# A change to a kernel

A Trainium2 kernel in raw Bass. Each change is traced through the code before it is run; then its result is given, and at the end why.

## The inputs

From the reference program:

~~~python
D_MODEL = 1024
BATCH = 1
SEQ = 256
DEPTH = 1
DEC_BATCH = 8
DEC_SEQ = 1
PAST_LEN = 2048
PAGE_SIZE = 128
N_MEM = 256
CHUNK = 128
A_GROUPS = 4
A_GROUP_DIM = 128
A_WIDTH = A_GROUPS * A_GROUP_DIM
B_PAIRS = ((128, 1), (512, 4), (2048, 16))
B_HEADS_PER_GROUP = 4
B_HEADS = B_HEADS_PER_GROUP * len(B_PAIRS)
B_HEAD_DIM = 64
B_WIDTH = B_HEADS * B_HEAD_DIM
B_OUT = B_HEADS_PER_GROUP * B_HEAD_DIM
BAND_BLOCK = 128
C_HEADS = 4
C_HEAD_DIM = 128
C_WIDTH = C_HEADS * C_HEAD_DIM
N_BRANCH = 3
REL_BUCKETS = 32
REL_MAX_DIST = 2048
N_EXPERTS = 32
TOP_K = 4
D_FF = D_MODEL
SWIGLU_LIMIT = 7.0
SWIGLU_ALPHA = 1.702
MOE_BLOCK = 128
EPS = 1e-6
NEG_INF = -1e30
IN_SPLITS = (B_WIDTH, 2 * B_WIDTH, 3 * B_WIDTH, 3 * B_WIDTH + A_WIDTH, 3 * B_WIDTH + 2 * A_WIDTH, 3 * B_WIDTH + 2 * A_WIDTH + C_WIDTH)
IN_WIDTH = 3 * B_WIDTH + 2 * A_WIDTH + C_WIDTH + N_BRANCH * D_MODEL
kernel_name = 'hybrid_gmlp_dilated_moe_step'
~~~

The reference program's inputs, by name, type and shape:

~~~text
x_prompt: float32 [1, 256, 1024]
x_sample: float32 [8, 1, 1024]
cache_win0_kv: float32 [1, 8, 128, 2, 4, 64]
cache_win1_kv: float32 [1, 8, 512, 2, 4, 64]
cache_win2_kv: float32 [1, 8, 2048, 2, 4, 64]
cache_mem_kv: float32 [1, 8, 256, 2, 4, 128]
mem_prompt: float32 [1, 256, 1024]
rel_bias: float32 [32, 12]
norm_mix: float32 [1, 1024]
norm_mem: float32 [1, 1024]
w_in: float32 [1, 1024, 6912]
ln_v_g: float32 [1, 512]
ln_v_b: float32 [1, 512]
w_spatial: float32 [1, 4, 128, 128]
b_spatial: float32 [1, 4, 128]
w_mem_kv: float32 [1, 1024, 1024]
w_branch_a: float32 [1, 512, 1024]
w_branch_b: float32 [1, 256, 1024]
w_branch_c: float32 [1, 512, 1024]
w_out: float32 [1, 1024, 1024]
norm_ffn: float32 [1, 1024]
w_router: float32 [1, 1024, 32]
b_router: float32 [1, 32]
w_gate_up: float32 [1, 32, 1024, 2048]
b_gate_up: float32 [1, 32, 2048]
w_down: float32 [1, 32, 1024, 1024]
b_down: float32 [1, 32, 1024]
norm_final: float32 [1024]
~~~

## The kernel

This version passes the check below. Parts that the changes do not touch are left out, as marked.

~~~python
import math
from contextlib import ExitStack
import concourse.bass as bass
import numpy as np
from concourse import mybir
F32 = mybir.dt.float32
BF16 = mybir.dt.bfloat16
I32 = mybir.dt.int32
U32 = mybir.dt.uint32
ALU = mybir.AluOpType
ACT = mybir.ActivationFunctionType
AX = mybir.AxisListType
P = 128
D = 1024
KD = D // P
SEQ = 256
NS = 8
NT = SEQ + NS
TILES = ((0, 128), (128, 128), (256, NS))
PAIRS = ((128, 1), (512, 4), (2048, 16))
NG = len(PAIRS)
HPG = 4
NH = NG * HPG
HD = 64
BW = NH * HD
REL_BUCKETS = 32
REL_MAX_DIST = 2048
AG = 4
NM = 256
CH = 4
CD = 128
E = 32
TOPK = 4
EPS = 1e-6
NEG = -1e30
LIMIT = 7.0
ALPHA = 1.702
C_SCALE = 1.0 / math.sqrt(CD)
B_SCALE = 1.0 / math.sqrt(HD)
SLOTS = 64
PASSES = -(-NT // SLOTS)
CHUNKS = KD + KD // 2
USED = CHUNKS - 2
PAIRED = KD // 2
PARTS = 3
HANK = 384
QO, KO, VO, UO, ZO, CO, GO = 0, BW, 2 * BW, 3 * BW, 3 * BW + 512, 3 * BW + 1024, 3 * BW + 1536
def t5_bucket(dist):
    dist = np.maximum(np.asarray(dist), 0)
    exact = REL_BUCKETS // 2
    ratio = np.log(np.maximum(dist, exact) / exact) / math.log(REL_MAX_DIST / exact)
    large = np.minimum(exact + (ratio * (REL_BUCKETS - exact)).astype(np.int32), REL_BUCKETS - 1)
    return np.where(dist < exact, dist, large).astype(np.int32)
# ... lines 54 to 76 left out
    def cols(w, a, b):
        return w[0, :, a:b].rearrange("(k p) c -> p k c", p=P)
    def whole(w, p):
        return w[0].rearrange("(k p) c -> p k c", p=p)
    out = [("memk", cols(w_mem_kv, 0, 512)), ("memv", cols(w_mem_kv, 512, 1024))]
    out += [("in0", cols(w_in, 0, 512)), ("in1", cols(w_in, 512, 1024)), ("in2", cols(w_in, 1024, 1536))]
    out += [("v0", cols(w_in, VO, VO + 512)), ("v1", cols(w_in, VO + 512, VO + 768))]
    out += [("qc", cols(w_in, CO, CO + 512)), ("zv", cols(w_in, ZO, ZO + 512)), ("zu", cols(w_in, UO, UO + 512))]
    for n, (i, w, p) in {"a": (0, w_branch_a, P), "c": (2, w_branch_c, P), "b": (1, w_branch_b, HD)}.items():
        g = GO + i * D
        out += [("g" + n + "0", cols(w_in, g, g + 512)), ("w" + n, whole(w, p)), ("g" + n + "1", cols(w_in, g + 512, g + D))]
    out += [("o0", cols(w_out, 0, 512)), ("o1", cols(w_out, 512, 1024))]
    return out
def schedule():
    s = [("vec",), ("wsp",)] + [("rel", g) for g in range(NG)] + [("sbias",)]
    s += [("memT", k) for k in range(KD)] + [("kc", h) for h in range(CH)] + [("xT", k) for k in range(KD)]
    s += [("vc", t) for t in range(2)] + [("kct", t) for t in range(2)]
    s += [("q", m) for m in range(6)] + [("k", m) for m in range(6)]
    s += [("v", t, 0) for t in range(3)] + [("v", t, 1) for t in range(3)]
    s += [("kt", t, n) for t in range(3) for n in range(2)] + [("qc", m) for m in range(4)]
    s += [("qs", 0), ("qs", 1), ("qcs",), ("vts",), ("selfb",)]
    big = [("zv", t) for t in range(3)] + [("zu", m) for m in range(4)]
    for b in range(NS):
        if b == 3:
            s += [("norm_v",)]
        s += [("sk", b, 0), ("sk", b, 1), ("skc", b)]
        if b < len(big):
            s += [big[b]]
    s += [("vat",), ("sp", 0), ("sp", 1), ("sp", 2), ("sp", 3), ("slog",)]
    units = [("C", h, t) for t in range(2) for h in range(CH)] + [("B", h, t) for t in range(2) for h in range(HPG)]
    for n in range(len(units) + 2):
        if n < len(units):
            s += [("score", n, units[n])]
        if n < 16:
            s += [("p" if n % 2 == 0 else "g", "a", n // 2)]
        if 1 <= n <= len(units):
            s += [("turn", n - 1, units[n - 1])]
        if n >= 2:
            s += [("mix", n - 2, units[n - 2])]
        if n == 4:
            s += [("ssum",)]
    for b in range(NS):
        s += [("sv", b)]
    for br in "cb":
        if br == "b":
            s += [("bias",)]
        for m in range(KD):
            s += [("p", br, m), ("g", br, m)]
    s += [("wos", 0), ("wos", 1), ("wo", 0, 0), ("woz", 0), ("wo", 0, 1), ("woz", 1), ("scale", 0), ("hi", 2), ("hi", 0)]
    s += [("wo", 1, 0), ("xt", 2, 0), ("xt", 0, 0), ("rest", 2), ("wo", 1, 1), ("xt", 0, 1), ("xt", 1, 0), ("scale", 1), ("xt", 1, 1)]
    s += [("rest", 0), ("hi", 1), ("lo", 2), ("rt",), ("rest", 1), ("lg",), ("top",), ("lo", 0), ("lo", 1), ("pos",)]
    return s
ROTATING = {"vec", "wsp", "rel", "sbias", "memT", "kc", "xT", "vc", "kct", "q", "k", "v", "kt", "qc", "qs", "qcs", "vts",
            "selfb", "sk", "skc", "zv", "zu", "vat", "sp", "p", "g", "ssum", "sv", "wos", "wo", "woz", "xt", "rt", "lg", "pos"}
LAST_USE = {("kc", 3): 0, ("vc", 1): 1, ("q", 3): 2, ("k", 1): 3, ("k", 5): 4, ("v", 2, 0): 5, ("v", 2, 1): 6, ("qc", 3): 7,
# ... lines 132 to 138 left out
NORMED = {2: 0, 0: 1, 1: 2}
ROWS_DONE = {("wo", 0, 0): 1, ("woz", 0): 2, ("wo", 0, 1): 3, ("woz", 1): 4, ("wo", 1, 0): 5, ("wo", 1, 1): 6}
def build(nc, I, C, O):
# ... lines 142 to 147 left out
    with ExitStack() as ctx:
        def sb(name, shape, dt=F32):
            return ctx.enter_context(nc.sbuf_tensor(name, shape, dt))
        def sem(name):
            return ctx.enter_context(nc.semaphore(name))
# ... lines 153 to 155 left out
        def block_view(name, p=P):
            n = block_at[name] % 4
            k = blocks[block_at[name]][1].shape[1]
            c = blocks[block_at[name]][1].shape[2]
            return ring[0:p, n * 4096:n * 4096 + k * c].rearrange("p (k c) -> p k c", k=k)
        def chunk_slot(k):
            return k if k < 4 else 4 + (k - 2) % 8
        def chunk_view(k):
            n = chunk_slot(k)
            return weights_at[:, n * 2048:(n + 1) * 2048]
# ... lines 166 to 169 left out
        mem_tok = scratch[:, 3584:3584 + 2048].rearrange("p (t c) -> p t c", t=2)
# ... lines 171 to 174 left out
        memT = merged[:, :, 0:NM]
        x1 = sb("x1", [P, 3, D])
# ... lines 177 to 183 left out
        kc = sb("kc", [P, CH * NM + 2 * 1024])
# ... lines 185 to 190 left out
        lnw = bT_all[:, 0:1024].rearrange("p (a c) -> p a c", a=2)
# ... lines 192 to 195 left out
        ident, triu, before, flip, valid = (sq[:, 0:P], sq[:, P:2 * P], sq[:, 2 * P:3 * P], sq[:, 3 * P:4 * P],
                                            sq[:, 4 * P:4 * P + 3])
        ones = sb("ones", [P, P])
        wspT = sb("wspT", [P, AG, P])
        wsp = sb("wsp", [P, AG, P])
        bsp = sb("bsp", [P, AG, P])
        w00 = sb("w00", [P, AG])
        vecr = sb("vecr", [3 * KD, P])
        vec = sb("vec", [P, 3 * KD])
        g_mix, g_mem, g_ffn = vec[:, 0:KD], vec[:, KD:2 * KD], vec[:, 2 * KD:3 * KD]
        rel = sb("rel", [REL_BUCKETS + 1, NH])
        selh = va[0:REL_BUCKETS + 1, :, :].rearrange("p t c -> p (t c)")[:, 0:NG * HANK].rearrange("p (g x) -> p g x", g=NG)
        pair = sb("pair", [P, 2 * NT])
        sels = pair[0:REL_BUCKETS, 0:(NG + 1) * P].rearrange("p (g x) -> p g x", g=NG + 1)
        hrow = scratch[0:HPG, 6656:6656 + NG * HANK].rearrange("p (g x) -> p g x", g=NG)
        stat = sb("stat", [P, 40])
# ... lines 212 to 215 left out
        sbias = sb("sbias", [P, 2 * NH])
# ... lines 217 to 228 left out
        wr = sb("wr", [P, KD, E])
        br = sb("br", [P, E])
# ... lines 231 to 250 left out
        small = uT[:, :, :].rearrange("p a b -> p (a b)")
# ... lines 252 to 269 left out
        psum = ctx.enter_context(nc.psum_tensor("psum", [P, 8 * 512], F32))
        bank = [psum[:, n * 512:(n + 1) * 512] for n in range(4)]
        wide = [psum[:, (4 + 2 * n) * 512:(6 + 2 * n) * 512] for n in range(2)]
        p_h, p_hT, p_y, p_x = psum[:, 0:1024], psum[:, 1024:2048].rearrange("p (k s) -> p k s", k=KD), wide[0][:, 0:512], wide[0][:, 512:1024]
        p_a = [[psum[:, n * 512:n * 512 + NT] for n in pair_of] for pair_of in ((2, 3), (6, 7))]
        p_gT = wide[1][:, 0:NT]
        square_out = (wide[1], bT_all, wide[0])
        rel_rows = nc.dram_tensor("rel_rows", [NG, HPG, HANK], F32)
        s_sq, s_vecr, s_wsp, s_rel, s_sels, s_lnw, s_bsp, s_w00 = (sem("in_" + n) for n in (
            "square", "vectors", "wsp", "rel", "sample", "lnw", "bsp", "w00"))
        s_router_in, s_gfin_in, s_brow_in, s_grow_in = sem("in_router"), sem("in_gfin"), sem("in_brow"), sem("in_g_ffn_row")
        s_mem_in, s_x_in, s_xagain = sem("in_mem"), sem("in_x"), sem("in_x_again")
        s_block_in = [sem(f"block_in{n}") for n in range(4)]
        s_chunk_in = [sem(f"chunk_in{n}") for n in range(CHUNKS)]
        s_used = sem("chunks_used")
        s_job = sem("job_done")
        s_taken = [sem(f"taken{n}") for n in range(3)]
        s_done = {n: sem("ready_" + n) for n in (
            "ones", "vec", "wspT", "rel_aug", "hrow", "sbias", "xn", "memn", "memT", "xT", "kcT", "kvc", "q", "k", "v", "ktok", "qc",
            "qs", "vts", "sdiag", "selfb", "sk", "va", "vraw", "uT", "aT", "sexp", "sprob", "parmax", "bs", "cs", "th", "merged",
            "masks", "posm", "bexp", "lgs")}
# ... lines 291 to 296 left out
        s_ss, s_ms, s_rt, s_rs = sem("sum_squares"), sem("mean_square"), sem("root"), sem("inv_root")
# ... lines 298 to 306 left out
        s_acczero = sem("acc_zeroed")
        s_iota = sem("iota")
        s_finj, s_fin, s_finT = sem("final_turned"), sem("final_rows"), sem("final_added")
        def taken(eng, *s):
            eng.wait_ge(s_taken[job[s] % 3], job[s] // 3 + 1)
        block = ctx.enter_context(nc.Block())
        @block.sync
        def _(sp):
            with nc.allow_non_contiguous_dma(reason="small vectors"):
                sp.dma_start(mem_tok, I["mem_prompt"][0].rearrange("(t p) c -> p t c", p=P)).then_inc(s_mem_in, 16)
                sp.dma_start(x1[:, 0:2, :], I["x_prompt"][0].rearrange("(t p) c -> p t c", p=P)).then_inc(s_x_in, 16)
                sp.dma_start(x1[0:NS, 2, :], I["x_sample"][:, 0, :]).then_inc(s_x_in, 16)
            copies = []
            for b in range(NS):
                copies.append((2, slice(b, b + 1)))
                if b == 3:
                    copies.append((1, slice(0, 4)))
            copies += [(1, slice(4, 8)), (0, slice(0, 8))]
            def shift(g, bs):
                w = PAIRS[g][0]
                src = caches[g][0, bs, 1:w].rearrange("b w a h c -> b (w a h c)")
                dst = O[6 + g][0, bs, 0:w - 1].rearrange("b w a h c -> b (w a h c)")
                sp.dma_start(dst, src).then_inc(s_copy, 16)
            for n, (name, src) in enumerate(blocks):
                if n >= 4:
                    sp.wait_ge(s_job, last_job[n - 4])
                sp.dma_start(block_view(name, src.shape[0]), src).then_inc(s_block_in[n % 4], 16)
                if n == 0:
                    sp.wait_ge(s_vecr, 48)
                    sp.wait_ge(s_wsp, 16)
                    sp.wait_ge(s_rel, 32)
                    sp.wait_ge(s_sels, 16)
                if 10 <= n and copies:
                    shift(*copies.pop(0))
                if name == "gc1":
                    sp.wait_ge(s_mixed, 2 * (CH + HPG))
                    sp.dma_start(x1[:, 0:2, :], I["x_prompt"][0].rearrange("(t p) c -> p t c", p=P)).then_inc(s_xagain, 16)
                    sp.dma_start(x1[0:NS, 2, :], I["x_sample"][:, 0, :]).then_inc(s_xagain, 16)
                    sp.wait_ge(s_kvcout, 16)
                    sp.dma_start(brow, I["b_gate_up"][0]).then_inc(s_brow_in, 16)
                    sp.dma_start(g_row, I["norm_ffn"].to_broadcast([P, D])).then_inc(s_grow_in, 16)
            for c in copies:
                shift(*c)
            def chunk(e, k):
                s = chunk_slot(k)
                if k < KD:
                    src = I["w_gate_up"][0, e, k * P:(k + 1) * P, :]
                    dst = chunk_view(k)
                else:
                    r = (k - KD) * 2 * P
                    src = I["w_down"][0, e, r:r + 2 * P, :].rearrange("(p j) c -> p j c", p=P)
                    dst = chunk_view(k).rearrange("p (j c) -> p j c", j=2)
                sp.dma_start(dst, src).then_inc(s_chunk_in[s], 16)
            def chunk_dyn(e, k):
                s = chunk_slot(k)
                if k < KD:
                    src = I["w_gate_up"][0, bass.ds(e, 1), k * P:(k + 1) * P, :].rearrange("e p c -> p (e c)")
                    dst = chunk_view(k)
                else:
                    r = (k - KD) * 2 * P
                    src = I["w_down"][0, bass.ds(e, 1), r:r + 2 * P, :].rearrange("e (p j) c -> p (e j) c", p=P)
                    dst = chunk_view(k).rearrange("p (j c) -> p j c", j=2)
                sp.dma_start(dst, src).then_inc(s_chunk_in[s], 16)
            for k in range(CHUNKS):
                if k < 4:
                    sp.wait_ge(s_mixed, 2 * (CH + HPG))
                    taken(sp, "sv", NS - 1)
                else:
                    sp.wait_ge(s_job, last_job[{6: 17, 8: 18, 10: 19, 4: 20}[chunk_slot(k) // 2 * 2]])
                chunk(0, k)
            def one_expert(n33, n32, e):
                for k in range(CHUNKS):
                    if k == CHUNKS - 1:
                        sp.wait_ge(s_y, n33 + 1)
                    elif k == KD - 1:
                        sp.wait_ge(s_gu, n32 * 2)
                    elif k < KD:
                        sp.wait_ge(s_used, n32 * USED + (k + 1 - USED))
                    else:
                        sp.wait_ge(s_used, n32 * USED + (k - USED))
                    chunk_dyn(e, k)
# ... lines 388 to 395 left out
            sp.wait_ge(s_fin, 1)
            sp.dma_start(O[0][0, 0:P], x1[:, 0, :]).then_inc(s_out, 16)
            sp.wait_ge(s_fin, 2)
            sp.dma_start(O[0][0, P:2 * P], x1[:, 1, :]).then_inc(s_out, 16)
            sp.wait_ge(s_fin, 3)
            sp.dma_start(O[1][:, 0, :], x1[0:NS, 2, :]).then_inc(s_out, 16)
            sp.wait_ge(s_out, 48)
            sp.wait_ge(s_copy, 16 * 11)
        @block.gpsimd
        def _(pool):
            nc.gpsimd.iota(iota[:], [[1, SLOTS * PASSES]], base=1, channel_multiplier=0,
                           allow_small_or_imprecise_dtypes=True).then_inc(s_iota, 1)
            taken(pool, "rel", NG - 1)
            pool.dma_start(rel_rows[:].rearrange("g h x -> h g x"), hrow).then_inc(s_hstore, 16)
            pool.wait_ge(s_hstore, 16)
            src = bass.AP(rel_rows, 0, [[1, P], [HANK, NH], [1, 2 * P]])
            taken(pool, "xT", KD - 1)
            pool.dma_start(hank, src).then_inc(s_hank, 16)
            def stream(n):
                b, a = n % NS, n // NS
                if n >= 2:
                    pool.wait_ge(s_kv_used, n - 1)
                for g, (w, dil) in enumerate(PAIRS):
                    src = caches[g][0, b, :, a].rearrange("(j r) h c -> j r (h c)", r=dil)[:, 0, :]
                    pool.dma_start(kv_b[n % 2][:, g, :], src).then_inc(s_kvin[n % 2], 16)
                src = I["cache_mem_kv"][0, b, :, a].rearrange("(t p) h c -> p t (h c)", p=P)
                pool.dma_start(kv_c[n % 2], src).then_inc(s_kvin[n % 2], 16)
            stream(0)
            stream(1)
            taken(pool, "kct", 1)
            dst = O[5][0, 0].rearrange("(t p) a h c -> p t (a h c)", p=P)
            pool.dma_start(dst, kvc).then_inc(s_kvcout, 16)
            taken(pool, "v", 2, 1)
            taken(pool, "kt", 2, 1)
            for a, rows in ((0, k_tok), (1, v_tok)):
                for g, (w, _) in enumerate(PAIRS):
                    c = slice(g * 256, (g + 1) * 256)
                    first = 0 if w >= SEQ else 1
                    dst = O[2 + g][0, 0, :, a].rearrange("(t p) h c -> p t (h c)", p=P)
                    pool.dma_start(dst, rows[:, first:2, c]).then_inc(s_kvout, 16)
                    pool.dma_start(O[6 + g][0, :, w - 1, a].rearrange("b h c -> b (h c)"), rows[0:NS, 2, c]).then_inc(s_kvout, 16)
            for n in range(2, NS + 2):
                stream(n)
            pool.wait_ge(s_done["va"], 1)
            pool.dma_start(O[9][0, :, 0].rearrange("b g c -> b (g c)"), va[0:NS, 2, :]).then_inc(s_vaout, 16)
            pool.wait_ge(s_done["lgs"], 1)
            nc.gpsimd.partition_all_reduce(smax[:], samp[:], P, bass.bass_isa.ReduceOp.max).then_inc(s_done["parmax"], 1)
            for n in range(NS + 2, 2 * NS):
                stream(n)
            pool.wait_ge(s_job, job[("rt",)] + 1)
            nc.gpsimd.memset(y_tok, 0.0).then_inc(s_yzero, 1)
            nc.gpsimd.memset(acc[:], 0.0).then_inc(s_acczero, 1)
            pool.wait_ge(s_yzero, 1)
            pool.dma_start(y_upper[0:E, :], I["b_down"][0, :, 0:512]).then_inc(s_bdown, 16)
            pool.dma_start(y_lower[0:E, :], I["b_down"][0, :, 512:1024]).then_inc(s_bdown, 16)
            pool.wait_ge(s_kvcout, 16)
            pool.wait_ge(s_kvout, 16 * 12)
            pool.wait_ge(s_vaout, 16)
        @block.tensor
        def _(pe):
            def mm(out, lhsT, rhs, start=True, stop=True, **kw):
                return nc.tensor.matmul(out, lhsT, rhs, start=start, stop=stop, **kw)
            def turn(out, in_, n):
                return nc.tensor.transpose(out, in_, ident[0:n, 0:n])
            landed = set()
            def weights(name):
                n = block_at[name]
                if name not in landed:
                    pe.wait_ge(s_block_in[n % 4], 16 * (n // 4 + 1))
                    landed.add(name)
                return block_view(name, blocks[n][1].shape[0])
            def wide_tile(out, w, m, rhs, kn=KD):
                for k in range(kn):
                    last = mm(out, w[:, k, m * P:(m + 1) * P], rhs[:, k, :], k == 0, k == kn - 1)
                return last
            def row_tile(out, lhs, w, t, n):
                t0, tn = TILES[t]
                for k in range(KD):
                    last = mm(out[0:tn, 0:n], lhs[:, k, t0:t0 + tn], w[:, k, 0:n], k == 0, k == KD - 1)
                return last
            pe.wait_ge(s_sq, 16)
            pe.wait_ge(s_done["ones"], 2)
            for s in steps:
# ... lines 479 to 484 left out
                if kind == "vec":
                    pe.wait_ge(s_vecr, 48)
                    last = turn(o[:, 0:3 * KD], vecr[:], 3 * KD)
                elif kind == "wsp":
                    pe.wait_ge(s_wsp, 16)
                    for g in range(AG):
                        last = turn(o[:, g * P:(g + 1) * P], wsp[:, g, :], P)
                elif kind == "rel":
                    g, = a
                    pe.wait_ge(s_rel, 32)
                    last = mm(o[0:HPG, 0:HANK], rel[:, g * HPG:(g + 1) * HPG], selh[:, g, :])
                elif kind == "sbias":
                    pe.wait_ge(s_sels, 16)
                    for g in range(NG):
                        h4 = slice(g * HPG, (g + 1) * HPG)
# ... lines 500 to 506 left out
                elif kind == "xT":
                    k, = a
                    pe.wait_ge(s_done["xn"], 1)
                    for t, (t0, tn) in enumerate(TILES):
                        last = turn(o[:, t0:t0 + tn], x1[0:tn, t, k * P:(k + 1) * P], tn)
# ... lines 512 to 671 left out
                elif kind == "rt":
                    pe.wait_ge(s_router_in, 32)
                    for x in (("xt", 2, 0), ("xt", 0, 0), ("xt", 0, 1), ("xt", 1, 0), ("xt", 1, 1)):
                        taken(pe, *x)
# ... lines 676 to 692 left out
            def gather(count):
                pe.wait_ge(s_p, count)
                for k in range(KD):
                    ks, out = slice(k * P, (k + 1) * P), p_x[:, k * SLOTS:(k + 1) * SLOTS]
                    for t in range(2):
                        for n in range(PARTS):
                            mm(out, xparts[:, n, t, ks], sel_p[:, t, :], t + n == 0, False)
                    last = mm(out, xparts[0:PARTS * E, 0, 2, ks], sel_p[0:PARTS * E, 2, :], False, True)
                last.then_inc(s_gath, 1)
            def scatter(n33, j):
                if j >= 2:
                    pe.wait_ge(s_acc, n33 * KD + 2 * (j - 1))
                cs = slice(j * P, (j + 1) * P)
                mm(p_a[j % 2][0], y_upper[:, cs], gT[0:SLOTS, :])
                mm(p_a[j % 2][1], y_lower[:, cs], gT[SLOTS:2 * SLOTS, :]).then_inc(s_scat, 1)
            def turn_gates():
                for t, (t0, tn) in enumerate(TILES):
                    last = turn(p_gT[:, t0:t0 + tn], sel_g[0:tn, t, :], tn)
                last.then_inc(s_gturn, 1)
            def column_pair(out, stationary, left, right, first, final):
                mm(out[0:SLOTS], stationary, left, first, final, skip_group_check=True)
                return mm(out[SLOTS:2 * SLOTS], stationary, right, first, final, skip_group_check=True)
# ... lines 715 to 790 left out
        def _(dve):
            done = [0]
            def seq(ins):
                done[0] += 1
                ins.then_inc(s_dve, 1)
                dve.wait_ge(s_dve, done[0])
            def rms_scale(r, n, count):
                dve.wait_ge(s_ss, count)
                nc.vector.tensor_scalar(r, r, 1.0 / n, EPS, ALU.mult, ALU.add).then_inc(s_ms, 1)
            V = nc.vector
            V.memset(ones[:], 1.0).then_inc(s_done["ones"], 1)
            seq(V.memset(stat[:], 1.0))
            V.memset(rel[REL_BUCKETS:REL_BUCKETS + 1, :], 1.0).then_inc(s_done["ones"], 1)
            rms_scale(stat[:, 0:2], D, 2)
            dve.wait_ge(s_rt, 1)
            seq(V.reciprocal(stat[:, 0:2], stat[:, 0:2]))
            for t in range(2):
                ins = V.tensor_scalar(mem_tok[:, t, :], mem_tok[:, t, :], stat[:, t:t + 1], None, ALU.mult)
                if t == 0:
                    seq(ins)
            ins.then_inc(s_done["memn"], 1)
            rms_scale(stat[:, 2:5], D, 5)
            dve.wait_ge(s_rt, 2)
            seq(V.reciprocal(stat[:, 2:5], stat[:, 2:5]))
            for t, (_, tn) in enumerate(TILES):
                ins = V.tensor_scalar(x1[0:tn, t, :], x1[0:tn, t, :], stat[0:tn, 2 + t:3 + t], None, ALU.mult)
                if t < 2:
                    seq(ins)
            ins.then_inc(s_done["xn"], 1)
            for s in steps:
                kind, a = s[0], s[1:]
                if kind in ROTATING:
                    n = job[s]
                    o = bank[n % 3]
                    free = s_taken[n % 3]
                    def ready(n=n):
                        dve.wait_ge(s_job, n + 1)
                    def own(n=n):
                        dve.wait_ge(s_taken[n % 3], n // 3 + 1)
                if kind == "vec":
                    ready()
                    V.tensor_copy(vec[:], o[:, 0:3 * KD]).then_inc(free, 1)
                    own()
                elif kind == "wsp":
                    ready()
                    V.tensor_tensor(wspT[:], o.rearrange("p (g i) -> p g i", g=AG),
                                        triu.unsqueeze(1).to_broadcast([P, AG, P]), ALU.mult).then_inc(free, 1)
                elif kind == "sbias":
                    ready()
                    V.tensor_copy(sbias[:], o[:, 0:2 * NH]).then_inc(free, 1)
                    own()
                elif kind == "memT":
                    k, = a
                    ready()
                    V.tensor_scalar(memT[:, k, :], o[:, 0:NM], g_mem[:, k:k + 1], None, ALU.mult).then_inc(free, 1)
                elif kind == "xT":
                    k, = a
                    ready()
                    V.tensor_scalar(hT[:, k, :], o[:, 0:NT], g_mix[:, k:k + 1], None, ALU.mult).then_inc(free, 1)
                elif kind == "q":
                    ready()
                    V.tensor_scalar(qT[:, a[0], :], o[:, 0:NT], B_SCALE, None, ALU.mult).then_inc(free, 1)
                elif kind == "kt":
                    t, n2 = a
                    tn = TILES[t][1]
# ... lines 856 to 897 left out
                elif kind == "norm_v":
# ... lines 899 to 903 left out
                    dve.sem_inc(s_ms, 1)
                    dve.wait_ge(s_rt, 3)
                    seq(V.reciprocal(stat[:, 8:11], stat[:, 8:11]))
                    dve.wait_ge(s_lnw, 32)
                    for t, (_, tn) in enumerate(TILES):
                        v = va[0:tn, t, :]
# ... lines 910 to 913 left out
                elif kind == "vat":
                    dve.wait_ge(s_bsp, 16)
                    dve.wait_ge(s_w00, 16)
                    taken(dve, "zu", AG - 1)
                    ready()
                    t3 = tmp[0][:, 0:AG * NS].rearrange("p (g b) -> p g b", g=AG)
                    V.tensor_tensor(t3, o[:, 0:AG * NS].rearrange("p (g b) -> p g b", g=AG),
                                        w00[:].unsqueeze(2).to_broadcast([P, AG, NS]), ALU.mult).then_inc(free, 1)
                    own()
                    seq(V.tensor_tensor(t3, t3, bsp[:, :, 0:1].to_broadcast([P, AG, NS]), ALU.add))
                    V.tensor_tensor(uT[:, :, SEQ:NT], uT[:, :, SEQ:NT], t3, ALU.mult).then_inc(s_done["aT"], 1)
                elif kind == "sp":
# ... lines 926 to 928 left out
                    V.tensor_tensor(t2, o[:, 0:SEQ].rearrange("p (t i) -> p t i", t=2),
                                        bsp[:, g, :].unsqueeze(1).to_broadcast([P, 2, P]), ALU.add).then_inc(free, 1)
                    own()
                    seq(V.tensor_tensor(uT[:, g, 0:SEQ], uT[:, g, 0:SEQ], tmp[1][:, 0:SEQ], ALU.mult))
# ... lines 933 to 954 left out
                elif kind == "ssum":
                    ready()
                    seq(V.tensor_tensor(smax[:, 0:NS * NH], o[:, 0:NS * NH], sself[:], ALU.add))
                    V.tensor_copy(smax[:, NS * NH:], o[:, NS * NH:NS * (NH + 2 * CH)]).then_inc(free, 1)
                    own()
                    t3 = stot[:, 0:NS * HPG].rearrange("p (b h) -> p b h", b=NS)
# ... lines 961 to 974 left out
                elif kind == "sv":
                    b, = a
                    ready()
                    seq(V.tensor_tensor(bT[:, :, SEQ + b:SEQ + b + 1], o[0:HD, 0:HPG].unsqueeze(2), vself[:, :, b:b + 1], ALU.add))
                    V.tensor_copy(qcT[:, :, SEQ + b:SEQ + b + 1], o[:, HPG:HPG + CH].unsqueeze(2)).then_inc(free, 1)
                    dve.sem_inc(s_kv_used, 1)
                elif kind == "score":
# ... lines 982 to 984 left out
                    if what == "C":
                        seq(V.tensor_reduce(m, wide[0][:, 0:NM], AX.X, ALU.max))
                        V.tensor_scalar(m, m, -C_SCALE, None, ALU.mult).then_inc(s_max, 1)
                    else:
                        nk = (t + 1) * P
                        src = wide[0][:, 0:768].rearrange("p (g k) -> p g k", g=NG)[:, :, 0:nk]
                        seq(V.tensor_reduce(m, src, AX.XY, ALU.max))
                        V.tensor_scalar(m, m, -1.0, None, ALU.mult).then_inc(s_max, 1)
                    dve.wait_ge(s_exp, n2 + 1)
                    r = stat[:, 18 + n2 % 2:19 + n2 % 2]
# ... lines 995 to 1040 left out
                elif kind == "scale":
# ... lines 1042 to 1044 left out
                    seq(V.tensor_tensor(stat[:, cs], stat[:, cs.start + 8:cs.stop + 8], stat[:, cs.start + 11:cs.stop + 11], ALU.add))
                    V.tensor_scalar(stat[:, cs], stat[:, cs], 1.0 / D, EPS, ALU.mult, ALU.add).then_inc(s_ms, 1)
                    dve.wait_ge(s_rt, 4 + g)
                    V.reciprocal(stat[:, cs], stat[:, cs]).then_inc(s_scale, 1)
                elif kind == "rest":
                    t, = a
# ... lines 1051 to 1073 left out
                elif kind == "lg":
                    ready()
                    dve.wait_ge(s_router_in, 32)
                    dve.wait_ge(s_scale, 2)
                    for t, (_, tn) in enumerate(TILES):
                        ins = V.scalar_tensor_tensor(lg[0:tn, t, :], o[0:tn, t * E:(t + 1) * E], stat[0:tn, 24 + NORMED[t]:25 + NORMED[t]],
                                                     br[0:tn, :], ALU.mult, ALU.add)
                        if t < 2:
                            seq(ins)
                    ins.then_inc(free, 1)
                    own()
                elif kind == "top":
# ... lines 1086 to 1101 left out
            def count_over():
                n = job[("pos",)]
                seq(V.tensor_reduce(most, bank[n % 3][0:1, 3 * E:4 * E], AX.X, ALU.max))
                V.tensor_copy(over[:], most).then_inc(s_taken[n % 3], 1)
                dve.wait_ge(s_taken[n % 3], n // 3 + 1)
                dve.sem_inc(s_done["posm"], 1)
            def gate_weights():
                dve.wait_ge(s_texp, 1)
                seq(V.tensor_tensor(gw, ex, msk, ALU.mult))
                seq(V.tensor_reduce(gsum, gw, AX.X, ALU.add))
                seq(V.reciprocal(gsum, gsum))
                seq(V.tensor_tensor(gw, gw, gsum.unsqueeze(2).to_broadcast([P, 3, E]), ALU.mult))
                seq(V.tensor_scalar(gws[:], gw, 1.0 / ALPHA, None, ALU.mult))
                seq(V.memset(sel_b, 0.0))
                gate_slots = sel_g.rearrange("p t (a z e) -> p t a z e", a=2, z=2)
                seq(V.memset(sel_g, 0.0))
                V.tensor_copy(gate_slots[:, :, :, 0, :], gw.unsqueeze(2).to_broadcast([P, 3, 2, E])).then_inc(s_pg, 1)
            def select_p(b, e):
                first = iota[:, b * SLOTS:(b + 1) * SLOTS] if isinstance(b, int) else iota[:, bass.ds(b * SLOTS, SLOTS)]
                place = posm[:, :, e:e + 1] if isinstance(e, int) else posm[:, :, bass.ds(e, 1)]
                V.tensor_tensor(sel_p, first.unsqueeze(1).to_broadcast([P, 3, SLOTS]), place.to_broadcast([P, 3, SLOTS]),
                                ALU.is_equal).then_inc(s_p, 1)
            def add_up(n33, j):
                dve.wait_ge(s_scat, n33 * PAIRED + (j + 1))
                for c, part in ((j, 0), (PAIRED + j, 1)):
                    V.tensor_tensor(acc[:, c, :], p_a[j % 2][part], acc[:, c, :], ALU.add).then_inc(s_acc, 1)
# ... lines 1128 to 1168 left out
            for t, (_, tn) in enumerate(TILES):
                dve.wait_ge(s_finj, t + 1)
                V.tensor_tensor(x1[0:tn, t, :], x1[0:tn, t, :], wide[t % 2][0:tn, :], ALU.add).then_inc(s_finT, 1)
            rms_scale(stat[:, 28:31], D, 14)
            dve.wait_ge(s_rt, 6)
            seq(V.reciprocal(stat[:, 28:31], stat[:, 28:31]))
            dve.wait_ge(s_gfin_in, 16)
# ... lines 1176 to 1179 left out
        def _(act):
            A = nc.scalar
            done = [0]
            def seq(ins):
                done[0] += 1
                ins.then_inc(s_act, 1)
                act.wait_ge(s_act, done[0])
            with nc.allow_non_contiguous_dma(reason="small vectors"):
                act.dma_start(sq[:], C["square"]).then_inc(s_sq, 16)
                for n, name in enumerate(("norm_mix", "norm_mem", "norm_ffn")):
                    act.dma_start(vecr[n * KD:(n + 1) * KD, :], I[name][0].rearrange("(k p) -> k p", p=P)).then_inc(s_vecr, 16)
                act.dma_start(wsp[:], I["w_spatial"][0].rearrange("g i j -> i g j")).then_inc(s_wsp, 16)
                act.dma_start(rel[0:REL_BUCKETS, :], I["rel_bias"]).then_inc(s_rel, 16)
                act.dma_start(selh.rearrange("p g x -> p (g x)"), C["hankel"]).then_inc(s_rel, 16)
                act.dma_start(sels.rearrange("p g x -> p (g x)"), C["sample"]).then_inc(s_sels, 16)
                act.dma_start(lnw[:, 0, :], I["ln_v_g"].to_broadcast([P, 512])).then_inc(s_lnw, 16)
                act.dma_start(lnw[:, 1, :], I["ln_v_b"].to_broadcast([P, 512])).then_inc(s_lnw, 16)
                act.dma_start(bsp[:].rearrange("p g i -> p (g i)"),
                              I["b_spatial"].rearrange("d g i -> d (g i)").to_broadcast([P, AG * P])).then_inc(s_bsp, 16)
                act.dma_start(w00[:], I["w_spatial"][:, :, 0, 0].to_broadcast([P, AG])).then_inc(s_w00, 16)
                act.dma_start(wr[:], I["w_router"][0].rearrange("(k p) e -> p k e", p=P)).then_inc(s_router_in, 16)
                act.dma_start(br[:], I["b_router"].to_broadcast([P, E])).then_inc(s_router_in, 16)
            def squares(dst, src, junk):
                A.activation(junk, src, ACT.Square, accum_out=dst).then_inc(s_ss, 1)
            junk = merged[:, :, :].rearrange("p a b -> p (a b)")
            act.wait_ge(s_dve, 1)
            act.wait_ge(s_mem_in, 16)
            for t in range(2):
                squares(stat[:, t:t + 1], mem_tok[:, t, :], junk[:, t * D:(t + 1) * D])
            act.wait_ge(s_ms, 1)
            A.activation(stat[:, 0:2], stat[:, 0:2], ACT.Sqrt).then_inc(s_rt, 1)
            act.wait_ge(s_x_in, 32)
            junk2 = qk[:, :, :].rearrange("p a b -> p (a b)")
            for t, (_, tn) in enumerate(TILES):
                squares(stat[0:tn, 2 + t:3 + t], x1[0:tn, t, :], junk2[0:tn, t * D:(t + 1) * D])
            act.wait_ge(s_ms, 2)
            A.activation(stat[:, 2:5], stat[:, 2:5], ACT.Sqrt).then_inc(s_rt, 1)
            for s in steps:
                kind, a = s[0], s[1:]
                if kind in ROTATING:
                    n = job[s]
                    o = bank[n % 3]
                    free = s_taken[n % 3]
                    def take(out, in_, name, n=n, free=free):
                        act.wait_ge(s_job, n + 1)
                        A.copy(out, in_).then_inc(free, 1)
                if kind == "rel":
                    take(hrow[:, a[0], :], o[0:HPG, 0:HANK], "hrow")
                elif kind == "kc":
                    take(kcT[:, a[0], :], o[:, 0:NM], "kcT")
                elif kind == "vc":
                    take(kvc[:, a[0], 512:1024], o, "kvc")
                elif kind == "kct":
                    take(kvc[:, a[0], 0:512], o, "kvc")
                elif kind == "k":
                    take(kT[:, a[0], :], o[:, 0:NT], "k")
# ... lines 1236 to 1247 left out
                elif kind == "norm_v":
                    act.wait_ge(s_ms, 3)
                    A.activation(stat[:, 8:11], stat[:, 8:11], ACT.Sqrt).then_inc(s_rt, 1)
                elif kind == "slog":
                    act.wait_ge(s_done["lgs"], 2)
# ... lines 1253 to 1298 left out
                elif kind == "scale":
                    g, = a
                    cs = slice(24, 26) if g == 0 else slice(26, 27)
                    act.wait_ge(s_ms, 4 + g)
                    A.activation(stat[:, cs], stat[:, cs], ACT.Sqrt).then_inc(s_rt, 1)
                elif kind == "hi":
                    t, = a
# ... lines 1306 to 1331 left out
            def take_x(n33):
                act.wait_ge(s_gath, n33 + 1)
                A.copy(xg, p_x.rearrange("p (k s) -> p k s", k=KD)).then_inc(s_xf, 1)
            def take_gates(n32):
                act.wait_ge(s_gturn, n32 + 1)
                A.copy(gT, p_gT).then_inc(s_gT, 1)
# ... lines 1338 to 1359 left out
            for t, (_, tn) in enumerate(TILES):
                act.wait_ge(s_finT, t + 1)
                squares(stat[0:tn, 28 + t:29 + t], x1[0:tn, t, :], xr[0:tn, t, :])
            act.wait_ge(s_ms, 6)
            A.activation(stat[:, 28:31], stat[:, 28:31], ACT.Sqrt).then_inc(s_rt, 1)
_INS = ["x_prompt", "x_sample", "cache_win0_kv", "cache_win1_kv", "cache_win2_kv", "cache_mem_kv", "mem_prompt", "rel_bias", "norm_mix",
        "norm_mem", "w_in", "ln_v_g", "ln_v_b", "w_spatial", "b_spatial", "w_mem_kv", "w_branch_a", "w_branch_b", "w_branch_c", "w_out",
        "norm_ffn", "w_router", "b_router", "w_gate_up", "b_gate_up", "w_down", "b_down", "norm_final"]
_OUTS = [(1, SEQ, D), (NS, 1, D), (1, 1, 128, 2, HPG, HD), (1, 1, 256, 2, HPG, HD), (1, 1, 256, 2, HPG, HD), (1, 1, NM, 2, CH, CD),
         (1, NS, 128, 2, HPG, HD), (1, NS, 512, 2, HPG, HD), (1, NS, 2048, 2, HPG, HD), (1, NS, 1, AG, 128)]
def kernel(**inputs):
# ... lines 1371 to 1373 left out
    arrays, ins, consts = {}, {}, {}
    for name in _INS:
        a = np.ascontiguousarray(inputs[name])
        arrays[f"in_{name}"] = a
        ins[name] = nc.dram_tensor(f"in_{name}", a.shape, mybir.dt.from_np(a.dtype), kind="ExternalInput").ap()
    for name, a in shape_constants().items():
        arrays[f"const_{name}"] = a
        consts[name] = nc.dram_tensor(f"const_{name}", a.shape, F32, kind="ExternalInput").ap()
    outs = [nc.dram_tensor(f"out_{i}", shape, F32, kind="ExternalOutput").ap() for i, shape in enumerate(_OUTS)]
# ... lines 1383 to 1386 left out
~~~

## The check

Each version is built for the chip and then run in the instruction-level simulator with its race detector on. The run must end, and the outputs must be finite and agree with the reference within bounds. A version can fail by a data race, a semaphore race, a deadlock, NaN or inf, wrong values, a read of memory that it has not written, or a refusal by the build. The simulator fills memory that was never written with NaN and refuses most reads of bytes that still belong to an earlier tile.

## Change 1, to the kernel above

~~~diff
--- before.py
+++ after.py
@@ -88,10 +88,9 @@
     out += [("o0", cols(w_out, 0, 512)), ("o1", cols(w_out, 512, 1024))]
     return out
 def schedule():
-    s = [("vec",), ("wsp",)] + [("rel", g) for g in range(NG)] + [("sbias",)]
-    s += [("memT", k) for k in range(KD)] + [("kc", h) for h in range(CH)] + [("xT", k) for k in range(KD)]
+    s = [("vec",)] + [("memT", k) for k in range(KD)] + [("xn",)] + [("kc", h) for h in range(CH)] + [("xT", k) for k in range(KD)]
     s += [("vc", t) for t in range(2)] + [("kct", t) for t in range(2)]
-    s += [("q", m) for m in range(6)] + [("k", m) for m in range(6)]
+    s += [("q", m) for m in range(6)] + [("rel", g) for g in range(NG)] + [("sbias",), ("wsp",)] + [("k", m) for m in range(6)]
     s += [("v", t, 0) for t in range(3)] + [("v", t, 1) for t in range(3)]
     s += [("kt", t, n) for t in range(3) for n in range(2)] + [("qc", m) for m in range(4)]
     s += [("qs", 0), ("qs", 1), ("qcs",), ("vts",), ("selfb",)]
@@ -313,7 +312,8 @@
         @block.sync
         def _(sp):
             with nc.allow_non_contiguous_dma(reason="small vectors"):
-                sp.dma_start(mem_tok, I["mem_prompt"][0].rearrange("(t p) c -> p t c", p=P)).then_inc(s_mem_in, 16)
+                for t in range(2):
+                    sp.dma_start(mem_tok[:, t, :], I["mem_prompt"][0, t * P:(t + 1) * P, :]).then_inc(s_mem_in, 16)
                 sp.dma_start(x1[:, 0:2, :], I["x_prompt"][0].rearrange("(t p) c -> p t c", p=P)).then_inc(s_x_in, 16)
                 sp.dma_start(x1[0:NS, 2, :], I["x_sample"][:, 0, :]).then_inc(s_x_in, 16)
             copies = []
@@ -331,11 +331,6 @@
                 if n >= 4:
                     sp.wait_ge(s_job, last_job[n - 4])
                 sp.dma_start(block_view(name, src.shape[0]), src).then_inc(s_block_in[n % 4], 16)
-                if n == 0:
-                    sp.wait_ge(s_vecr, 48)
-                    sp.wait_ge(s_wsp, 16)
-                    sp.wait_ge(s_rel, 32)
-                    sp.wait_ge(s_sels, 16)
                 if 10 <= n and copies:
                     shift(*copies.pop(0))
                 if name == "gc1":
@@ -405,6 +400,19 @@
         def _(pool):
             nc.gpsimd.iota(iota[:], [[1, SLOTS * PASSES]], base=1, channel_multiplier=0,
                            allow_small_or_imprecise_dtypes=True).then_inc(s_iota, 1)
+            pool.wait_ge(s_x_in, 32)
+            with nc.allow_non_contiguous_dma(reason="small vectors"):
+                pool.dma_start(wsp[:], I["w_spatial"][0].rearrange("g i j -> i g j")).then_inc(s_wsp, 16)
+                pool.dma_start(rel[0:REL_BUCKETS, :], I["rel_bias"]).then_inc(s_rel, 16)
+                pool.dma_start(selh.rearrange("p g x -> p (g x)"), C["hankel"]).then_inc(s_rel, 16)
+                pool.dma_start(sels.rearrange("p g x -> p (g x)"), C["sample"]).then_inc(s_sels, 16)
+                pool.dma_start(lnw[:, 0, :], I["ln_v_g"].to_broadcast([P, 512])).then_inc(s_lnw, 16)
+                pool.dma_start(lnw[:, 1, :], I["ln_v_b"].to_broadcast([P, 512])).then_inc(s_lnw, 16)
+                pool.dma_start(bsp[:].rearrange("p g i -> p (g i)"),
+                              I["b_spatial"].rearrange("d g i -> d (g i)").to_broadcast([P, AG * P])).then_inc(s_bsp, 16)
+                pool.dma_start(w00[:], I["w_spatial"][:, :, 0, 0].to_broadcast([P, AG])).then_inc(s_w00, 16)
+                pool.dma_start(wr[:], I["w_router"][0].rearrange("(k p) e -> p k e", p=P)).then_inc(s_router_in, 16)
+                pool.dma_start(br[:], I["b_router"].to_broadcast([P, E])).then_inc(s_router_in, 16)
             taken(pool, "rel", NG - 1)
             pool.dma_start(rel_rows[:].rearrange("g h x -> h g x"), hrow).then_inc(s_hstore, 16)
             pool.wait_ge(s_hstore, 16)
@@ -809,14 +817,6 @@
                 if t == 0:
                     seq(ins)
             ins.then_inc(s_done["memn"], 1)
-            rms_scale(stat[:, 2:5], D, 5)
-            dve.wait_ge(s_rt, 2)
-            seq(V.reciprocal(stat[:, 2:5], stat[:, 2:5]))
-            for t, (_, tn) in enumerate(TILES):
-                ins = V.tensor_scalar(x1[0:tn, t, :], x1[0:tn, t, :], stat[0:tn, 2 + t:3 + t], None, ALU.mult)
-                if t < 2:
-                    seq(ins)
-            ins.then_inc(s_done["xn"], 1)
             for s in steps:
                 kind, a = s[0], s[1:]
                 if kind in ROTATING:
@@ -843,6 +843,15 @@
                     k, = a
                     ready()
                     V.tensor_scalar(memT[:, k, :], o[:, 0:NM], g_mem[:, k:k + 1], None, ALU.mult).then_inc(free, 1)
+                elif kind == "xn":
+                    rms_scale(stat[:, 2:5], D, 5)
+                    dve.wait_ge(s_rt, 2)
+                    seq(V.reciprocal(stat[:, 2:5], stat[:, 2:5]))
+                    for t, (_, tn) in enumerate(TILES):
+                        ins = V.tensor_scalar(x1[0:tn, t, :], x1[0:tn, t, :], stat[0:tn, 2 + t:3 + t], None, ALU.mult)
+                        if t < 2:
+                            seq(ins)
+                    ins.then_inc(s_done["xn"], 1)
                 elif kind == "xT":
                     k, = a
                     ready()
@@ -1188,23 +1197,13 @@
                 act.dma_start(sq[:], C["square"]).then_inc(s_sq, 16)
                 for n, name in enumerate(("norm_mix", "norm_mem", "norm_ffn")):
                     act.dma_start(vecr[n * KD:(n + 1) * KD, :], I[name][0].rearrange("(k p) -> k p", p=P)).then_inc(s_vecr, 16)
-                act.dma_start(wsp[:], I["w_spatial"][0].rearrange("g i j -> i g j")).then_inc(s_wsp, 16)
-                act.dma_start(rel[0:REL_BUCKETS, :], I["rel_bias"]).then_inc(s_rel, 16)
-                act.dma_start(selh.rearrange("p g x -> p (g x)"), C["hankel"]).then_inc(s_rel, 16)
-                act.dma_start(sels.rearrange("p g x -> p (g x)"), C["sample"]).then_inc(s_sels, 16)
-                act.dma_start(lnw[:, 0, :], I["ln_v_g"].to_broadcast([P, 512])).then_inc(s_lnw, 16)
-                act.dma_start(lnw[:, 1, :], I["ln_v_b"].to_broadcast([P, 512])).then_inc(s_lnw, 16)
-                act.dma_start(bsp[:].rearrange("p g i -> p (g i)"),
-                              I["b_spatial"].rearrange("d g i -> d (g i)").to_broadcast([P, AG * P])).then_inc(s_bsp, 16)
-                act.dma_start(w00[:], I["w_spatial"][:, :, 0, 0].to_broadcast([P, AG])).then_inc(s_w00, 16)
-                act.dma_start(wr[:], I["w_router"][0].rearrange("(k p) e -> p k e", p=P)).then_inc(s_router_in, 16)
-                act.dma_start(br[:], I["b_router"].to_broadcast([P, E])).then_inc(s_router_in, 16)
             def squares(dst, src, junk):
                 A.activation(junk, src, ACT.Square, accum_out=dst).then_inc(s_ss, 1)
             junk = merged[:, :, :].rearrange("p a b -> p (a b)")
             act.wait_ge(s_dve, 1)
-            act.wait_ge(s_mem_in, 16)
+            A.activation(stat[:, 39:40], stat[:, 39:40], ACT.Sqrt)
             for t in range(2):
+                act.wait_ge(s_mem_in, 16 * (t + 1))
                 squares(stat[:, t:t + 1], mem_tok[:, t, :], junk[:, t * D:(t + 1) * D])
             act.wait_ge(s_ms, 1)
             A.activation(stat[:, 0:2], stat[:, 0:2], ACT.Sqrt).then_inc(s_rt, 1)
@@ -1212,8 +1211,6 @@
             junk2 = qk[:, :, :].rearrange("p a b -> p (a b)")
             for t, (_, tn) in enumerate(TILES):
                 squares(stat[0:tn, 2 + t:3 + t], x1[0:tn, t, :], junk2[0:tn, t * D:(t + 1) * D])
-            act.wait_ge(s_ms, 2)
-            A.activation(stat[:, 2:5], stat[:, 2:5], ACT.Sqrt).then_inc(s_rt, 1)
             for s in steps:
                 kind, a = s[0], s[1:]
                 if kind in ROTATING:
@@ -1223,7 +1220,10 @@
                     def take(out, in_, name, n=n, free=free):
                         act.wait_ge(s_job, n + 1)
                         A.copy(out, in_).then_inc(free, 1)
-                if kind == "rel":
+                if kind == "xn":
+                    act.wait_ge(s_ms, 2)
+                    A.activation(stat[:, 2:5], stat[:, 2:5], ACT.Sqrt).then_inc(s_rt, 1)
+                elif kind == "rel":
                     take(hrow[:, a[0], :], o[0:HPG, 0:HANK], "hrow")
                 elif kind == "kc":
                     take(kcT[:, a[0], :], o[:, 0:NM], "kcT")
~~~

### Trace

1. Hunks, in order.
 - `schedule()`: `vec`, 8 `memT`, new `xn`, 4 `kc`, 8 `xT`, then `vc`, `kct`, 6 `q`. The 3 `rel`, `sbias` and `wsp` now follow `q`.
 - SP: the `mem_tok` load becomes two DMAs, one per `t`, both on `s_mem_in`, total 32.
 - SP: four waits after block 0 are removed (`s_vecr`, `s_wsp`, `s_rel`, `s_sels`).
 - Pool: `wait_ge(s_x_in, 32)` and ten small loads are added (`wsp`, `rel`, `selh`, `sels`, `lnw` twice, `bsp`, `w00`, `wr`, `br`).
 - DVE: the x normalisation moves from the prologue into step `xn` (`stat[:, 2:5]`, `x1`, `s_ms`, `s_done["xn"]`).
 - ACT: the same ten loads are removed, a Sqrt on `stat[:, 39:40]` is added, and the wait becomes `16 * (t + 1)` per half. The second root moves into step `xn`.

2. Schedule and bank rotation. `xn` is not in `ROTATING`, so the printed loops on DVE and ACT give it no bank. Jobs run: vec 0, memT 1-8, kc 9-12, xT 13-20, vc 21-22, kct 23-24, q 25-30, rel 31-33, sbias 34, wsp 35, k 36-41. The total before `k` is still 36, so `k` and all later jobs keep their numbers. Job 31 uses bank 1 and `s_taken[1]`; its reader waits `s_job >= 32`. `taken(pool, "rel", 2)` is job 33, waiting `s_taken[0] >= 12`, which jobs 0,3,...,33 reach. The numbers close. The lines that build `job` and the head of the PE loop are left out.

3. Does `memT` read `vec` too early? DVE runs `V.tensor_copy(vec[:], ...)` and then `own()`, which is `wait_ge(s_taken[0], 1)`. Only job 0 can supply that first increment. `g_mem` is written before the first `memT` scaling.

4. Can the `xn` step block? On DVE, `rms_scale(stat[:, 2:5], D, 5)` waits `s_ss >= 5`. ACT produces squares 1-2 for memory and 3-5 for x before entering its loop. ACT has no printed work for `vec` or `memT`, so it reaches `xn` and waits `s_ms >= 2`. DVE raised 1 in the prologue and raises the second in `xn`. The root then brings `s_rt` to 2, and DVE goes on. PE waits `s_done["xn"] >= 1` at `xT`, after `xn` in order. `norm_v` keeps count 3. There is no cycle here.

5. Junk areas. The memory squares write `merged`, whose columns are also `memT`. DVE writes `memT` only after waiting `s_ss >= 2`, so both squares are complete. The x squares write `qk` and precede the `q` copies through `s_ss` 5 and `s_done["xn"]`. Both uses are ordered.

6. Pool loads. Is each new destination filled before its reader?
 - PE `rel` waits `s_rel >= 32`, and `sbias` waits `s_sels >= 16`. PE `wsp` waits `s_wsp >= 16`.
 - DVE waits `s_lnw >= 32`, `s_bsp >= 16`, `s_w00 >= 16` and `s_router_in >= 32`.
 
 Each is the full total for its semaphore. DVE's memset of `rel` row 32 is disjoint from rows 0-31. Pool needs only `s_x_in`, raised by SP before any wait, so the loads precede `taken(pool, "rel", 2)` without a cycle. They are plain same-type DMAs to SBUF, legal from GpSimd.

7. Aliases of later `rel` and `sbias`. `selh` lies in `va` and `sels` in `pair`. `hrow` is scratch columns 6656-7807, clear of `mem_tok` at 3584-5631. The printed `va` work starts at `norm_v`, after `rel`. Other users of `pair` and scratch are in left-out lines. `hank` is still loaded after `s_hstore` and `taken(pool, "xT", 7)`.

8. Removed SP waits. They read nothing and guarded no SP buffer. Block DMAs 1-3 go out at once to separate ring slots, while blocks from 4 wait on `s_job`. The vector loads are now guarded by their readers. No ordering depended on them in the printed lines.

9. Warm-up root. `act.wait_ge(s_dve, 1)` orders it after `V.memset(stat[:], 1.0)`, so it takes the root of 1.0. Printed `stat` columns reach 37 through `cs.stop + 11` with stop 27. Column 39 is not otherwise touched in the printed text, and the value stays finite.

10. The split memory load. SP issues
 `sp.dma_start(mem_tok[:, t, :], ...).then_inc(s_mem_in, 16)`
 for t = 0 and t = 1 with no wait between. ACT then does
 `act.wait_ge(s_mem_in, 16 * (t + 1))` followed by `squares(stat[:, t:t + 1], mem_tok[:, t, :], ...)`.
 For t = 0 the threshold is 16, while two DMAs that add up to 32 are in flight. Does 16 prove that half 0 has landed?

11. Each half has 128 partitions, so k = 16 and every participating DMA engine posts a +1. The Trainium skill's page "DMA: Bandwidth & Descriptors" says completion is not FIFO per issuing engine, and that two in-flight DMAs sharing a semaphore can fill each other's count. With 15 increments from half 0 and one from half 1, the wait passes while some partitions of `mem_tok[:, 0, :]` are unwritten. Nothing between the two issues on SP closes this. ACT has no other wait on that load.

12. What of t = 1? Threshold 32 is the full total, so both halves have landed. DVE's scaling follows `s_ss >= 2`, whose second square comes after the 32, so it is safe. The exposed access is the first square's read. The old text had one DMA of 16 and a wait for 16, which was exact. `s_x_in` has two DMAs too, but both its waiters ask for 32.

13. Weighing. The rotation, the `xn` chain and the moved loads close on the printed lines, apart from aliases in left-out parts. The fault is the wait at 16 on `s_mem_in`, which increments of either DMA can meet. It comes at the very start and does not depend on data. Its underlying effect is an unordered read of `mem_tok[:, 0, :]`, but the description that fits first is a wait met by different increments. In-order timing in a simulator could keep values right, yet the race detector is expected to report a semaphore race. A pass remains possible if it treats one queue's DMAs as ordered.

Verdict before the run: it fails with a semaphore race (chance of passing: 17 in 100).

### Result

The version failed with a semaphore race.

~~~text
SemaphoreRace: Activation (I-3715) waits for semaphore $112 in_mem >= 16, which can be met by SP (I-52) (incremented it to 16) and also by SP (I-53) (incremented it to 32): on hardware the wait may pass after either.
~~~

## Trying a fix

Steps 10 and 11 found this. `$112 in_mem` is `s_mem_in`; I-52 and I-53 are SP's two `mem_tok` DMAs, raising it to 16 and 32, and Activation's I-3715 is the `t` = 0 wait. Each half needs its own semaphore to keep the split.

~~~diff
--- before.py
+++ after.py
@@ -278,5 +278,6 @@
             "square", "vectors", "wsp", "rel", "sample", "lnw", "bsp", "w00"))
         s_router_in, s_gfin_in, s_brow_in, s_grow_in = sem("in_router"), sem("in_gfin"), sem("in_brow"), sem("in_g_ffn_row")
-        s_mem_in, s_x_in, s_xagain = sem("in_mem"), sem("in_x"), sem("in_x_again")
+        s_mem_in = [sem(f"in_mem{t}") for t in range(2)]
+        s_x_in, s_xagain = sem("in_x"), sem("in_x_again")
         s_block_in = [sem(f"block_in{n}") for n in range(4)]
         s_chunk_in = [sem(f"chunk_in{n}") for n in range(CHUNKS)]
@@ -314,5 +315,5 @@
             with nc.allow_non_contiguous_dma(reason="small vectors"):
                 for t in range(2):
-                    sp.dma_start(mem_tok[:, t, :], I["mem_prompt"][0, t * P:(t + 1) * P, :]).then_inc(s_mem_in, 16)
+                    sp.dma_start(mem_tok[:, t, :], I["mem_prompt"][0, t * P:(t + 1) * P, :]).then_inc(s_mem_in[t], 16)
                 sp.dma_start(x1[:, 0:2, :], I["x_prompt"][0].rearrange("(t p) c -> p t c", p=P)).then_inc(s_x_in, 16)
                 sp.dma_start(x1[0:NS, 2, :], I["x_sample"][:, 0, :]).then_inc(s_x_in, 16)
@@ -1204,5 +1205,5 @@
             A.activation(stat[:, 39:40], stat[:, 39:40], ACT.Sqrt)
             for t in range(2):
-                act.wait_ge(s_mem_in, 16 * (t + 1))
+                act.wait_ge(s_mem_in[t], 16)
                 squares(stat[:, t:t + 1], mem_tok[:, t, :], junk[:, t * D:(t + 1) * D])
             act.wait_ge(s_ms, 1)
~~~

Each memory semaphore now receives only one increment of 16, so ACT's wait for 16 covers exactly its half. The other moved loads are awaited at their full totals. One semaphore is added, and a left-out use of `s_mem_in` would break on the list, though none is likely. The larger risk is a second fault hidden by the early stop, likely in buffers sharing scratch, `va` or `pair` with the later `rel` and `sbias` steps. A pass is favoured. Chance of passing: 77 in 100.

The patched version passed the check.

The run confirms that the memory halves are now told apart, and no hidden second fault showed; the patched version was not run on a chip. The patch cures the fault, adds no order between the two loads and gives up no part of the change. A semaphore for each half is not the only way to keep the split: with one semaphore, a wait on SP for 16 between the two issues would also do, but it would order the loads. The forecast's remarks on scratch, `va`, `pair` and other uses of `s_mem_in` were guesses at left-out lines. The passing run tested the moved loads and steps together, and none alone.

## Why change 1 failed

Two DMAs in flight on one semaphore can fill each other's count, because their engines finish independently; a wait below the full total then does not show which has landed. The rule is in the Trainium skill's page "DMA: Bandwidth & Descriptors". Before the change one DMA raised the semaphore, so its 16 was the whole total.

By that page a chip can be harmed: `squares(...)` for t = 0 could read rows that have not landed.

The trace in hindsight. The verdict before the run was right. Steps 10 and 11 decided it. The result settles the doubt in step 13 whether the check would treat these two DMAs of one queue as ordered for this wait: it does not. Step 3 says of `own()` on `s_taken[0]` that "Only job 0 can supply that first increment", and that holds: job 3 (`memT` 2) also raises `s_taken[0]`, but DVE issues it only after the wait. Step 2's job numbers recount correctly (`kct` 23-24, `rel` 31-33, `k` from 36). Steps 2, 7 and 9 partly rested on left-out lines, and the patched version passed with those parts of the change in place.

To carry over. When one DMA is split into several so that a consumer can start on the first part, check whether the parts share a semaphore with no wait between their issues: a wait for less than the full total does not show which part has landed.
